# A change to a kernel

A Trainium2 kernel in raw Bass. Each change is traced through the code before it is run; then its result is given, and at the end why.

## The inputs

From the reference program:

~~~python
D_MODEL = 1024
BATCH = 1
SEQ = 1024
DEPTH = 1
DEC_BATCH = 8
DEC_SEQ = 1
PAST_LEN = 8192
PAGE_SIZE = 128
N_META = 16
EPS = 1e-6
GDN_HEADS = 4
GDN_DK = 128
GDN_DV = 128
GDN_CHUNK = 64
CONV_W = 4
GDN_QK_W = GDN_HEADS * GDN_DK
GDN_V_W = GDN_HEADS * GDN_DV
CONV_CH = 2 * GDN_QK_W + GDN_V_W
DA_HEADS = 4
DA_DQK = 64
DA_DV = 2 * DA_DQK
DA_QK_W = DA_HEADS * 2 * DA_DQK
DA_V_W = DA_HEADS * DA_DV
ROPE_DIM = DA_DQK // 4
ROPE_THETA = 500000.0
Q_BLOCK = 128
MIX_W = GDN_V_W + DA_V_W
PROJ_W = CONV_CH + GDN_V_W + 2 * GDN_HEADS + 2 * DA_QK_W + DA_V_W
N_GROUPS = 4
EXPERTS_PER_GROUP = 8
N_EXPERTS = N_GROUPS * EXPERTS_PER_GROUP
TOP_K = 2
D_EXPERT = 256
kernel_name = 'hymba_gdn_diffattn_hmoe_step'
~~~

The reference program's inputs, by name, type and shape:

~~~text
x_prompt: float32 [1, 1024, 1024]
x_sample: float32 [8, 1, 1024]
cache_k: float32 [1, 640, 128, 4, 128]
cache_v: float32 [1, 640, 128, 4, 128]
state_conv: float32 [1, 8, 3, 1536]
state_gdn: float32 [1, 8, 4, 128, 128]
page_table: int32 [8, 64]
meta_tokens: float32 [16, 1024]
w_norm_mix: float32 [1, 1024]
w_in: float32 [1, 1024, 3592]
w_conv: float32 [1, 4, 1536]
a_log: float32 [1, 4]
dt_bias: float32 [1, 4]
w_gnorm: float32 [1, 128]
lambda_q1: float32 [1, 64]
lambda_k1: float32 [1, 64]
lambda_q2: float32 [1, 64]
lambda_k2: float32 [1, 64]
w_subln: float32 [1, 128]
w_out: float32 [1, 1024, 1024]
w_norm_ffn: float32 [1, 1024]
w_group: float32 [1, 1024, 4]
w_expert: float32 [1, 1024, 32]
w_gate: float32 [1, 32, 1024, 256]
w_up: float32 [1, 32, 1024, 256]
w_down: float32 [1, 32, 256, 1024]
w_final: float32 [1024]
~~~

## The kernel

This version passes the check below. Parts that the changes do not touch are left out, as marked.

~~~python
import math
from contextlib import ExitStack, contextmanager
from dataclasses import dataclass
import numpy as np
import concourse.bass as bass
from concourse import mybir
F32 = mybir.dt.float32
I32 = mybir.dt.int32
BF16 = mybir.dt.bfloat16
U32 = mybir.dt.uint32
ALU = mybir.AluOpType
ACT = mybir.ActivationFunctionType
AX_X = mybir.AxisListType.X
# ... lines 14 to 18 left out
BS = 8
ROWS = LP + BS
TILES = -(-ROWS // P)
# ... lines 22 to 25 left out
DQ = 64
# ... lines 27 to 32 left out
C_DK = C_DQ + H * 2 * DQ
C_DV = C_DK + H * 2 * DQ
PROJ_W = C_DV + H * DV
HALF = DQ // 4 // 2
ROPE_THETA = 500000.0
PAST, PAGE = 8192, 128
N_PAGES = PAST // PAGE
# ... lines 40 to 62 left out
        self.eng, self.sem, self.per, self.base, self.n = eng, sem, per, 0, 0
# ... lines 64 to 82 left out
        last = times if step == 2 else 1.0
        ch.link(v.tensor_tensor(tmp, y, y, ALU.mult))
        ch.link(v.scalar_tensor_tensor(tmp, tmp, -0.5 * last, x, ALU.mult, ALU.mult))
        ch.link(v.scalar_tensor_tensor(y, tmp, 1.5 * last, y, ALU.add, ALU.mult))
def bc(ap, *shape):
    return ap.to_broadcast(list(shape))
CHUNK = 4
CHUNKS = N_PAGES // CHUNK
RING = 4
COLS = ((C_DQ, 512), (C_DK, 512), (C_DV, 512), (C_A, 2 * H), (0, 512), (512, 512), (1024, 512), (C_Z, 512))
LAST = TILES - 1
UNITS = [(0, LAST), (1, LAST)] + [(n, t) for n in range(2) for t in range(LAST)] + [(n, t) for n in range(2, len(COLS)) for t in (LAST, *range(LAST))]
TILE_ORDER = (LAST, *range(LAST))
FIRST_UNITS = 4
V_LAG = CHUNKS + 6
STEPS = BS * CHUNKS
UNIT_STEPS = STEPS - 4
def units_of(j):
    def begun(j):
        return min(len(UNITS), FIRST_UNITS + (j * (len(UNITS) - FIRST_UNITS)) // UNIT_STEPS)
    return range(begun(j), begun(j + 1))
PLACES = {"pd_vals": 0, "pd_w": 8192, "pd_vn": 12352, "pd_o": 13376, "pd_keys": 13888, "pd_q": 22080, "pd_xT": 26176, "pd_w_in": 35392,
          "pd_out": 43584, "pd_x": 45632, "pd_xn": 47680, "pd_w_norm": 48704, "pd_s": 49728, "pd_e": 50768, "pd_kn": 51288, "pd_zero": 51800,
          "gd_odp": 0, "gd_od": 512, "gd_dsq": 640, "gd_w_sub": 768, "gd_s1": 896, "gd_r1": 897, "gd_r2": 898,
          "gd_th": 13888, "gd_qkv": 15424, "gd_z": 18496, "gd_zt": 19008, "gd_zs": 19520, "gd_ug": 20544, "gd_kb": 21056, "gd_dt": 21568,
          "gd_vb": 22080, "gd_kbg": 23104, "gd_kw": 24128, "gd_dtu": 25152, "gd_osq": 25664,
          "gd_w_conv": 26176, "gd_egrow": 32320, "gd_kT": 33856, "gd_qT": 34368, "gd_kbT": 34880, "gd_cs": 35392, "gd_TT": 41536,
          "gd_LT": 43584, "gd_prod": 44608, "gd_nwT": 45120, "gd_qgT": 45632, "gd_qkT": 46656, "gd_u": 47680, "gd_low": 48192, "gd_on": 48704,
          "gd_levels": 49728, "gd_upper": 50624, "gd_ones": 50752, "gd_pairs_t": 50880, "gd_w_gn": 51008, "gd_S": 51288,
          "gd_ab": 51800, "gd_ga": 51872, "gd_gb": 51908, "gd_gc": 51944, "gd_gate": 51980, "gd_beta": 52016, "gd_beta_v": 52052, "gd_gu": 52088, "gd_bu": 52124,
          "gd_ss": 52160, "gd_rn": 52184, "gd_rt": 52196, "gd_gcol": 52208, "gd_glast": 52212, "gd_glg": 52216, "gd_eg": 52220, "gd_egl": 52224,
          "gd_a_log": 52228, "gd_dt_bias": 52232, "gd_rowmask": 52236, "gd_qk_scale": 51136}
RAM = 52256
def placed(ram, name, shape):
    at, n = PLACES[name], math.prod(shape[1:])
    flat = ram[0:shape[0], at:at + n]
    if len(shape) == 2:
        return flat
    dims = [f"d{i}" for i in range(len(shape) - 1)]
    return flat.rearrange(f"p ({' '.join(dims)}) -> p {' '.join(dims)}", **{d: n for d, n in zip(dims[1:], shape[2:])})
@dataclass
class Decoded:
# ... lines 125 to 130 stand in the diff
    pv_done: object
    o_copied: object
    o_stored: object
    sample_out: object
def project_and_decode(nc, ps, A, keep, ident, ctx, own, ram):
    def sb(n, s, d=F32):
        return ctx.enter_context(nc.sbuf_tensor("pd_" + n, s, d))
    def at(n, s):
        return placed(ram, "pd_" + n, s)
    def sem(n):
        return own("pd_" + n)
    def kept(n):
        return keep.enter_context(nc.semaphore("pd_" + n))
    HW = H * P
    C = 2 * H
    WP = 32
    NP1 = N_PAGES + 1
    NU = len(UNITS)
    NW, NO = 2, 4
    w_norm = at("w_norm", [P, D])
    x = at("x", [P, 2, D])
    xn = at("xn", [P, D])
    squares = ps[:, 2:4, :]
    sq, rs = sb("sq", [P, TILES]), sb("rs", [P, 2])
    xT = at("xT", [P, TILES, D])
    w_in = at("w_in", [P, NW, KD, 512])
    out = at("out", [P, NO, 512])
    zero = at("zero", [24, (CONV_W - 1) * PROJ_W // 24])
    pages, lane = sb("pages", [P, STEPS], I32), sb("lane", [P, STEPS], I32)
    keys, vals = at("keys", [P, RING, CHUNK, HW]), at("vals", [P, RING, CHUNK, HW])
    q, kn, vn = at("q", [P, BS, HW]), at("kn", [P, HW]), at("vn", [P, 2, HW])
    first, coef = sb("first", [P, 1]), sb("coef", [P, 2])
    s, e = at("s", [P, 2, NP1, C]), at("e", [P, NP1, C])
    w = at("w", [P, 2, NP1, WP])
    m, mx, l, lt, r = (sb(n, [P, C]) for n in ("m", "mx", "l", "lt", "r"))
    o = at("o", [P, HW])
    early = vals[:, RING - 1].rearrange("p a c -> p (a c)")
    qk_s, rot = early[0:BS, 0:2 * HW], early[0:BS, 1024:1536].rearrange("p (i c j) -> p i c j", i=4, j=HALF)
    lams, lprod = early[:, 1536:1792].rearrange("p (i j) -> p i j", i=4), early[:, 1792:1920].rearrange("p (i j) -> p i j", i=2)
    cos, sin = early[0:BS, 1920:1928], early[0:BS, 1928:1936]
    lsum, lexp = early[:, 1936:1938], early[:, 1938:1940]
    w_loaded = [sem(f"w_loaded{i}") for i in range(len(COLS))]
    c_loaded, d_loaded = sem("c_loaded"), sem("d_loaded")
    x_loaded = [sem("x_loaded0"), sem("x_loaded1")]
    cleared, zeroed = sem("cleared"), kept("zeroed")
    sq_ready, steps = sem("sq_ready"), sem("dve_steps")
    xn_ready, xnT_ready, xT_ready = sem("xn_ready"), sem("xnT_ready"), sem("xT_ready")
    mm_done, evac = sem("mm_done"), sem("evac")
    stored = [sem(f"stored{i}") for i in range(NO)]
# ... lines 180 to 190 stand in the diff
    def decode_sp(sp):
        def load_x(k):
            if k >= 2:
                sp.wait_ge(xn_ready, k - 1)
            sp.dma_start(x[:, k % 2, :], A["x"][TILE_ORDER[k] * P:(TILE_ORDER[k] + 1) * P, :]).then_inc(x_loaded[k % 2], 16)
        def load_w(n):
            c, wd = COLS[n]
            sp.dma_start(w_in[:, n % NW, :, 0:wd], A["w_in"][:, c:c + wd].rearrange("(c p) n -> p c n", p=P)).then_inc(w_loaded[n], 16)
        def store(u):
            (n, t), (c, wd) = UNITS[u], COLS[UNITS[u][0]]
            sp.wait_ge(evac, u + 1)
            sp.dma_start(A["proj"][t * P + CONV_W - 1:(t + 1) * P + CONV_W - 1, c:c + wd], out[:, u % NO, 0:wd]).then_inc(stored[u % NO], 16)
        load_x(0)
        sp.dma_start(ident[:], A["ident"]).then_inc(c_loaded, 16)
        sp.dma_start(w_norm[:], A["w_norm_mix"].partition_broadcast(P)).then_inc(c_loaded, 16)
        load_w(0)
        load_x(1)
        for dst, src in [(lane[:], A["lane"])] + \
                        [(pages[g * P // CHUNK:(g + 1) * P // CHUNK, :], A["page_table"][g, :].partition_broadcast(P // CHUNK)) for g in range(CHUNK)]:
            sp.dma_start(dst, src).then_inc(d_loaded, 16)
        load_w(1)
        for dst, src in [(cos[:], A["cos_s"]), (sin[:], A["sin_s"]), (first[:], A["first"])] + \
                        [(lams[:, i, :], A[n].partition_broadcast(P)) for i, n in enumerate(("lambda_q1", "lambda_q2", "lambda_k1", "lambda_k2"))]:
            sp.dma_start(dst, src).then_inc(d_loaded, 16)
        load_x(2)
        load_x(3)
        store(0)
        store(1)
        sp.wait_ge(stored[0], 16)
        sp.wait_ge(stored[1], 16)
        sp.dma_start(qk_s[:], A["proj"][row0:row0 + BS, C_DQ:C_DQ + 2 * HW]).then_inc(qk_loaded, 16)
        load_x(4)
        sp.wait_ge(rot_ready, 1)
        sp.dma_start(A["q_s"], qk_s[:, 0:HW]).then_inc(pre_stored, 16)
        sp.dma_start(A["s_k"], qk_s[:, HW:2 * HW]).then_inc(pre_stored, 16)
        sp.wait_ge(pre_stored, 32)
        sp.dma_start(q[:].rearrange("p b c -> p (b c)"), A["q_s"].rearrange("b c -> (b c)").partition_broadcast(P)).then_inc(q_loaded, 16)
        for k in range(5, TILES):
            load_x(k)
        sp.wait_ge(lam_ready, 3)
        sp.dma_start(A["coef"], coef[:]).then_inc(out_done, 16)
        sp.wait_ge(nulled, 1)
        sp.dma_start(kn[0:1, :], A["s_k"][0:1, :]).then_inc(new_loaded, 16)
        u = 2
        for j in range(STEPS + V_LAG):
            for u1 in units_of(j):
                while u <= u1 - 1:
                    store(u)
                    if u + 1 < NU and UNITS[u + 1][0] != UNITS[u][0] and UNITS[u + 1][0] + 1 < len(COLS) and UNITS[u + 1][0] >= 1:
                        sp.wait_ge(mm_done, u + 1)
                        load_w(UNITS[u + 1][0] + 1)
                    if UNITS[u] == (2, LAST):
                        sp.wait_ge(stored[u % NO], stores_before(u))
                        sp.dma_start(A["s_v"], A["proj"][row0:row0 + BS, C_DV:C_DV + HW]).then_inc(out_done, 16)
                        sp.wait_ge(out_done, 32)
                    u += 1
            b = (j - V_LAG) // CHUNKS
            if j >= V_LAG and (j - V_LAG) % CHUNKS == 11:
                if b >= 2:
                    sp.wait_ge(pv_done, b - 1)
                sp.dma_start(vn[0:1, b % 2, :], A["s_v"][b:b + 1, :]).then_inc(vn_loaded[b % 2], 16)
            b = j // CHUNKS
            if j < STEPS and j % CHUNKS == 1 and b:
                sp.wait_ge(kn_used, b)
                sp.dma_start(kn[0:1, :], A["s_k"][b:b + 1, :]).then_inc(new_loaded, 16)
        while u < NU:
            store(u)
            u += 1
        for i in range(NO):
            sp.wait_ge(stored[i], 16 * (NU // NO))
        sp.wait_ge(out_done, 32)
    def decode_pool(pool):
        pool.memset(zero[:], 0.0).then_inc(cleared, 1)
        pool.wait_ge(cleared, 1)
        pool.dma_start(A["proj"][0:CONV_W - 1, :].rearrange("i n -> (i n)").rearrange("(p n) -> p n", p=24), zero[:]).then_inc(zeroed, 16)
# ... lines 266 to 271 stand in the diff
        def values_of(j):
            if j >= RING:
                pool.wait_ge(v_used, j - RING + 1)
            pool.indirect_dma_start(out=vals[:, j % RING].rearrange("p a c -> p (a c)"), out_offset=None,
                                    in_=A["cache_v"].rearrange("g (l a) c -> (g l) (a c)", a=CHUNK),
                                    in_offset=bass.IndirectOffsetOnAxis(ap=pages[:, j:j + 1], axis=0)).then_inc(v_loaded[j % RING], 16)
        pool.wait_ge(pages_ready, 1)
        for j in range(RING):
            keys_of(j)
        for j in range(RING - 1):
            values_of(j)
        pool.wait_ge(pre_stored, 32)
        pool.wait_ge(lam_ready, 3)
        values_of(RING - 1)
        for j in range(STEPS + V_LAG):
            if j + RING < STEPS:
                keys_of(j + RING)
            if RING <= j - V_LAG + RING < STEPS:
                values_of(j - V_LAG + RING)
            b = j // CHUNKS
            if j < STEPS and j % CHUNKS == CHUNKS - 1:
                pool.wait_ge(m_ready, b + 1)
                pool.partition_all_reduce(mx[:], m[:], P, bass.bass_isa.ReduceOp.max).then_inc(mx_ready, 1)
            b = (j - 3) // CHUNKS
            if 0 <= b < BS and (j - 3) % CHUNKS == CHUNKS - 1:
                pool.wait_ge(l_ready, b + 1)
                pool.partition_all_reduce(lt[:], l[:], P, bass.bass_isa.ReduceOp.add).then_inc(lt_ready, 1)
        pool.wait_ge(zeroed, 16)
    def sample_out(act, b):
        act.wait_ge(pv_done, b + 1)
        if b:
            act.wait_ge(o_stored, 16 * H * b)
        act.activation(o[:], ps[:, 2 + b % 2, :], ACT.Copy).then_inc(o_copied, 1)
        act.wait_ge(o_copied, b + 1)
        for h in range(H):
            act.dma_start(A["o_s"][b * H + h, :, :], o[h:P:WP, h * DV:(h + 1) * DV]).then_inc(o_stored, 16)
    def decode_act(act):
        def square(k):
            act.wait_ge(x_loaded[k % 2], 16 * (k // 2 + 1))
            if k:
                act.wait_ge(sq_ready, k)
            act.activation(squares, x[:, k % 2, :].rearrange("p (a b) -> p a b", a=2), ACT.Square, accum_out=sq[:, k:k + 1]).then_inc(sq_ready, 1)
        def copy_xT(k):
            act.wait_ge(xnT_ready, k + 1)
            act.activation(xT[:, TILE_ORDER[k], :].rearrange("p (a b) -> p a b", a=2), ps[:, 0:2, :], ACT.Copy).then_inc(xT_ready, 1)
        def copy_out(u):
            wd = COLS[UNITS[u][0]][1]
            act.wait_ge(mm_done, u + 1)
# ... lines 320 to 325 stand in the diff
        square(2)
        copy_xT(1)
        copy_out(0)
        square(3)
        copy_out(1)
        square(4)
        copy_xT(2)
        act.wait_ge(lam_ready, 1)
        act.activation(lexp[:], lsum[:], ACT.Exp).then_inc(lam_ready, 1)
        for k in range(5, TILES):
            square(k)
# ... lines 337 to 346 stand in the diff
            if 0 <= b < BS and (j - 2) % CHUNKS == CHUNKS - 1:
                act.wait_ge(s_ready, b + 1)
                act.activation(e[:], s[:, b % 2], ACT.Exp, scale=DQ ** -0.5).then_inc(e_ready, 1)
            b = (j - V_LAG) // CHUNKS
            if j >= V_LAG and (j - V_LAG) % CHUNKS == CHUNKS - 1 and b < BS - 1:
                sample_out(act, b)
    def decode_dve(dve):
        v = nc.vector
        ch = Chain(dve, steps, 0)
        def norm(k):
            dve.wait_ge(sq_ready, k + 1)
            rsqrt(nc, ch, rs[:, 0:1], sq[:, k:k + 1], rs[:, 1:2], 1.0 / D, EPS)
            if k:
                dve.wait_ge(xnT_ready, k)
            v.scalar_tensor_tensor(xn[:], x[:, k % 2, :], rs[:, 0:1], w_norm[:], ALU.mult, ALU.mult).then_inc(xn_ready, 1)
        dve.wait_ge(c_loaded, 32)
        norm(0)
        ch.done(v.memset(w[:], 0.0))
        ch.done(v.memset(vn[:], 0.0))
        v.memset(kn[:], 0.0).then_inc(nulled, 1)
        norm(1)
        dve.wait_ge(d_loaded, 16 * (5 + 7))
        v.scalar_tensor_tensor(pages[:], pages[:], P // CHUNK, lane[:], ALU.mult, ALU.add).then_inc(pages_ready, 1)
        norm(2)
        ch.link(v.tensor_tensor(lprod[:], lams[:, 0:2, :], lams[:, 2:4, :], ALU.mult))
        v.tensor_reduce(lsum[:], lprod[:], AX_X, ALU.add).then_inc(lam_ready, 1)
        norm(3)
        dve.wait_ge(qk_loaded, 16)
        xq = qk_s[:].rearrange("p (c j) -> p c j", j=DQ)
        x1, x2 = xq[:, :, 0:HALF], xq[:, :, HALF:2 * HALF]
        cb, sb_ = (bc(a[:].rearrange("p (o j) -> p o j", o=1), BS, 16, HALF) for a in (cos, sin))
        ch.done(v.tensor_tensor(rot[:, 0], x1, cb, ALU.mult))
        ch.done(v.tensor_tensor(rot[:, 1], x2, sb_, ALU.mult))
        ch.done(v.tensor_tensor(rot[:, 2], x2, cb, ALU.mult))
        ch.link(v.tensor_tensor(rot[:, 3], x1, sb_, ALU.mult))
        ch.done(v.tensor_tensor(x1, rot[:, 0], rot[:, 1], ALU.subtract))
        ch.done(v.tensor_tensor(x2, rot[:, 2], rot[:, 3], ALU.add))
        ch.sync()
        dve.sem_inc(rot_ready, 1)
        norm(4)
        dve.wait_ge(lam_ready, 2)
        ch.done(v.memset(coef[:, 0:1], 1.0))
        ch.link(v.tensor_tensor(coef[:, 1:2], lexp[:, 1:2], lexp[:, 0:1], ALU.subtract))
        v.tensor_scalar(coef[:, 1:2], coef[:, 1:2], -LAM_INIT, None, ALU.add).then_inc(lam_ready, 1)
        def keys_times_query(j):
            dve.wait_ge(k_loaded[j % RING], 16 * (j // RING + 1))
            b = j // CHUNKS
            v.tensor_tensor(keys[:, j % RING], keys[:, j % RING], bc(q[:, b:b + 1, :], P, CHUNK, HW), ALU.mult).then_inc(k_mult, 1)
        def score(j):
            b, i = j // CHUNKS, j % CHUNKS
# ... lines 397 to 403 stand in the diff
            v.tensor_reduce(s[:, b % 2, N_PAGES, :], kn[:].rearrange("p (c j) -> p c j", j=DQ), AX_X, ALU.add).then_inc(kn_used, 1)
            dve.wait_ge(kn_used, b + 1)
# ... lines 406 to 411 stand in the diff
        def shift(b):
            dve.wait_ge(mx_ready, b + 1)
            v.tensor_tensor(s[:, b % 2], s[:, b % 2], bc(mx[:].rearrange("p (o c) -> p o c", o=1), P, NP1, C), ALU.subtract).then_inc(s_ready, 1)
        def total(b):
            dve.wait_ge(e_ready, b + 1)
            if b:
                dve.wait_ge(lt_ready, b)
            v.tensor_reduce(l[:], e[:].rearrange("p g c -> p c g"), AX_X, ALU.add).then_inc(l_ready, 1)
        def weights(b):
            dve.wait_ge(lt_ready, b + 1)
            ch.link(v.reciprocal(r[:], lt[:]))
            ch.link(v.tensor_tensor(r[:].rearrange("p (h c) -> p h c", c=2), r[:].rearrange("p (h c) -> p h c", c=2), bc(coef[:].rearrange("p (o c) -> p o c", o=1), P, H, 2), ALU.mult))
            ch.link(v.tensor_tensor(e[:], e[:], bc(r[:].rearrange("p (o c) -> p o c", o=1), P, NP1, C), ALU.mult))
            if b >= 2:
                dve.wait_ge(pv_done, b - 1)
            e2 = e[:].rearrange("p g (h c) -> p g h c", c=2)
            v.tensor_tensor(w[:, b % 2, :, 0:H], e2[:, :, :, 0], e2[:, :, :, 1], ALU.add).then_inc(w_ready, 1)
            dve.wait_ge(w_ready, b + 1)
        dve.wait_ge(lam_ready, 3)
        ch.sync()
        dve.wait_ge(q_loaded, 16)
        keys_times_query(0)
        for j in range(STEPS + 6):
            b, i = j // CHUNKS, j % CHUNKS
            if j + 1 < STEPS:
                keys_times_query(j + 1)
            if j < STEPS:
                score(j)
            if 5 + j < TILES:
                norm(5 + j)
            if i == CHUNKS - 3 and b < BS:
                new_key(b)
            if i == CHUNKS - 1 and b < BS:
                maximum(b)
            if i == 1 and b:
                shift(b - 1)
            if i == 2 and b:
                total(b - 1)
            if i == 5 and b:
                weights(b - 1)
    def decode_pe(pe):
# ... lines 453 to 456 left out
            for c in range(KD):
                last = pe.transpose(ps[:, c // 4, (c % 4) * P:(c % 4 + 1) * P], xn[:, c * P:(c + 1) * P], ident[:])
            last.then_inc(xnT_ready, 1)
        def unit(u):
            (n, t), wd = UNITS[u], COLS[UNITS[u][0]][1]
            pe.wait_ge(w_loaded[n], 16)
            if n < 2:
                pe.wait_ge(xT_ready, TILE_ORDER.index(t) + 1)
            if u >= 4:
                pe.wait_ge(evac, u - 3)
            for c in range(KD):
                last = pe.matmul(ps[:, 4 + u % 4, 0:wd], xT[:, t, c * P:(c + 1) * P], w_in[:, n % NW, c, 0:wd], start=(c == 0), stop=(c == KD - 1))
            last.then_inc(mm_done, 1)
        def weigh(j):
            b, i = j // CHUNKS, j % CHUNKS
            if i == 0:
                pe.wait_ge(w_ready, b + 1)
                if b >= 2:
                    pe.wait_ge(o_copied, b - 1)
            pe.wait_ge(v_loaded[j % RING], 16 * (j // RING + 1))
            for a in range(CHUNK):
                last = pe.matmul(ps[WP * a:WP * (a + 1), 2 + b % 2, :], w[:, b % 2, CHUNK * i + a, :], vals[:, j % RING, a, :],
                                 start=(i == 0), stop=(i == CHUNKS - 1 and a > 0))
            last.then_inc(v_used, 1)
            if i == CHUNKS - 1:
                pe.wait_ge(vn_loaded[b % 2], 16 * (b // 2 + 1))
                pe.matmul(ps[0:WP, 2 + b % 2, :], w[:, b % 2, N_PAGES, :], vn[:, b % 2, :], start=False, stop=True).then_inc(pv_done, 1)
        pe.wait_ge(c_loaded, 32)
        turn(0)
        turn(1)
        unit(0)
        unit(1)
        turn(2)
        for k in range(3, TILES):
            turn(k)
            if k < 5:
                unit(k - 1)
        for j in range(STEPS + V_LAG):
            for u in units_of(j):
# ... lines 496 to 502 stand in the diff
    def at(n, s):
        return placed(ram, "gd_" + n, s)
    def sem(n):
        return own("gd_" + n)
    def kept(n):
        return keep.enter_context(nc.semaphore("gd_" + n))
    HP = [P, H, P]
    HW = H * P
    upper, ones = at("upper", [P, P]), at("ones", [P, P])
    levels, pairs_t = at("levels", [P, 7, P]), at("pairs_t", [P, P])
    w_conv = at("w_conv", [P, CONV_W, CONV_CH])
    w_gn = at("w_gn", [P, DV])
    rowmask = at("rowmask", [P, TILES])
    a_log, dt_bias = at("a_log", [P, H]), at("dt_bias", [P, H])
    ab = at("ab", [P, TILES, 2 * H])
    ga, gb, gc = at("ga", [P, TILES, H]), at("gb", [P, TILES, H]), at("gc", [P, TILES, H])
    gate, beta, beta_v = at("gate", [P, TILES, H]), at("beta", [P, TILES, H]), at("beta_v", [P, TILES, H])
    gu, bu = at("gu", [P, TILES, H]), at("bu", [P, TILES, H])
    cs, th = at("cs", [P, CONV_W, CONV_CH]), at("th", [P, CONV_CH])
    qkv = at("qkv", [P, 2, 3, HW])
    ss, rn, rt = at("ss", [P, 2, 3 * H]), at("rn", [P, 3 * H]), at("rt", [P, 3 * H])
    gcol, glast, glg, eg, egl = (at(n, [P, H]) for n in ("gcol", "glast", "glg", "eg", "egl"))
    egrow = at("egrow", [P, 3, H, P])
    ug, dt, dtu = at("ug", HP), at("dt", HP), at("dtu", HP)
    kb, kT, qT, kbT = at("kb", HP), at("kT", HP), at("qT", HP), at("kbT", HP)
    vb, kbg, kw, qgT, qkT, LT = (at(n, [P, 2, H, P]) for n in ("vb", "kbg", "kw", "qgT", "qkT", "LT"))
    TT = at("TT", [P, 2, 2, H, P])
    prod, nwT, u, S = at("prod", HP), at("nwT", HP), at("u", HP), at("S", HP)
    qk_scale = at("qk_scale", [P, 2 * H])
    osq, on = at("osq", HP), at("on", [P, 2, H, P])
    z, zt, zs = at("z", [P, HW]), at("zt", [P, HW]), at("zs", [P, 2, HW])
    low = at("low", HP)
    odp = at("odp", [BS * H, CHUNK, DV])
    od, dsq, w_sub = at("od", [BS * H, DV]), at("dsq", [BS * H, DV]), at("w_sub", [BS * H, DV])
    s1, r1, r2 = at("s1", [BS * H, 1]), at("r1", [BS * H, 1]), at("r2", [BS * H, 1])
    g_loaded, w_loaded, c_loaded, od_loaded, od_ready = sem("g_loaded"), sem("w_loaded"), sem("c_loaded"), sem("od_loaded"), sem("od_ready")
    cs_loaded, z_loaded = sem("cs_loaded"), sem("z_loaded")
    gate_a, gate_b, gate_c = sem("gate_exp"), sem("gate_log"), sem("gates_ready")
    dsteps, asteps, psteps = sem("dve_steps"), sem("act_steps"), sem("pool_steps")
# ... lines 542 to 544 left out
        sem(n) for n in ("glg_ready", "egl_ready", "kb_ready", "vb_ready", "kbg_ready", "kw_ready", "dtu_ready", "qg_ready"))
    turned_ps, turned_ready, kk_ps, lt_ready, qk_done, L_ps, t0_ready = (
        sem(n) for n in ("turned_ps", "turned_ready", "kk_ps", "lt_ready", "qk_done", "L_ps", "t0_ready"))
    p_ps, p_ready, d_ps, t_ready = sem("p_ps"), sem("p_ready"), sem("d_ps"), sem("t_ready")
    w_ps, nw_ready, u_ps, u_ready, o_ps, s_ps, s_ready = (sem(n) for n in ("w_ps", "nw_ready", "u_ps", "u_ready", "o_ps", "s_ps", "s_ready"))
    osq_ready, o_read, zt_ready, zs_ready, on_ready, rn_ready, t1_ready = (sem(n) for n in ("osq_ready", "o_read", "zt_ready", "zs_ready", "on_ready", "rn_ready", "t1_ready"))
    on_stored, out_done = kept("on_stored"), sem("out_done")
    GROW, GCOL = 1, 2
    KT_PS, QT_PS, KBT_PS, KK_PS, QK_PS, L_PS = 0, 2, 1, 0, 2, 1
    D0, W_PS, U_PS, P_PS = 3, 5, 6, 7
    O_PS, S_PS = W_PS, U_PS
    def bank(b):
        return ps[:, b, :].rearrange("p (h j) -> p h j", h=H)
    def there(t):
        return 0 <= t < TILES
    def per_head(a, t):
        return bc(a[:, t:t + 1, :].rearrange("p t (h o) -> p (t h) o", o=1), *HP)
    def columns(a):
        return bc(a[:].rearrange("p (h o) -> p h o", o=1), *HP)
    def matrix(a):
        return bc(a.rearrange("p (o j) -> p o j", o=1), *HP)
    def gdn_sp(sp):
        sp.wait_ge(decode.zeroed, 16)
        for dst, src in ((ab[:], A["proj"][CONV_W - 1:CONV_W - 1 + RPAD, C_A:C_A + 2 * H].rearrange("(t p) c -> p t c", p=P)),
                         (rowmask[:], A["rowmask"]),
                         (a_log[:], A["a_log"].partition_broadcast(P)),
                         (dt_bias[:], A["dt_bias"].partition_broadcast(P))):
            sp.dma_start(dst, src).then_inc(g_loaded, 16)
        sp.wait_ge(decode.mm_done, len(UNITS))
        sp.dma_start(w_conv[:].rearrange("p i c -> p (i c)"), A["w_conv"].rearrange("i c -> (i c)").partition_broadcast(P)).then_inc(w_loaded, 16)
        def load_cs(t):
            if t:
                sp.wait_ge(cs_loaded, 64 * t)
                sp.wait_ge(qkv_ready, t)
            for i in range(CONV_W):
                sp.dma_start(cs[:, i, :], A["proj"][t * P + i:(t + 1) * P + i, 0:CONV_CH]).then_inc(cs_loaded, 16)
        def load_z(t):
            if t:
                sp.wait_ge(zs_ready, t)
            sp.dma_start(z[:], A["proj"][t * P + CONV_W - 1:(t + 1) * P + CONV_W - 1, C_Z:C_Z + HW]).then_inc(z_loaded, 16)
        load_cs(0)
        sp.wait_ge(decode.w_ready, BS)
        for dst, src in ((upper[:], A["upper"]), (ones[:], A["ones"]), (levels[:], A["levels"]), (pairs_t[:], A["pairs_t"]),
# ... lines 588 to 593 stand in the diff
                load_cs(t + 2)
            if there(t - 2):
                sp.wait_ge(on_ready, H * (t - 1))
                if t > 2:
                    sp.wait_ge(on_stored, 16 * (t - 2))
                sp.dma_start(A["mix"][(t - 2) * P:(t - 1) * P, 0:HW], on[:, t % 2].rearrange("p h j -> p (h j)")).then_inc(on_stored, 16)
            if t >= 0 and there(t + 1):
                load_z(t + 1)
            if t == 2:
                sp.wait_ge(decode.o_stored, 16 * H * BS)
                sp.dma_start(odp[:], A["o_s"]).then_inc(od_loaded, 16)
                sp.dma_start(w_sub[:], A["w_subln"].partition_broadcast(BS * H)).then_inc(od_loaded, 16)
        sp.wait_ge(od_ready, 1)
        for b in range(BS):
            sp.dma_start(A["mix"][LP + b, HW:2 * HW].rearrange("(h j) -> h j", h=H), od[b * H:(b + 1) * H, :]).then_inc(out_done, 16)
        sp.wait_ge(s_ready, 4 * TILES)
        sp.dma_start(A["p_gdn"].rearrange("h k v -> k h v"), S[:]).then_inc(out_done, 16)
        last = TILES - 1
        r0 = LP - last * P
        sp.dma_start(A["gates_s"][0], gu[r0:r0 + BS, last, :]).then_inc(out_done, 16)
        sp.dma_start(A["gates_s"][1], bu[r0:r0 + BS, last, :]).then_inc(out_done, 16)
        sp.wait_ge(out_done, 48 + 16 * BS)
        sp.wait_ge(on_stored, 16 * TILES)
    def gdn_pool(pool):
        ch = Chain(pool, psteps, 0)
        pool.wait_ge(c_loaded, 80)
        pool.wait_ge(gate_c, 1)
        def key_times_beta(t):
            pool.wait_ge(qk_ready, 2 * H * (t + 1))
            if t:
                pool.wait_ge(turned_ps, 3 * t)
                pool.wait_ge(kbg_ready, t)
            pool.tensor_tensor(kb[:], qkv[:, t % 2, 1, :].rearrange("p (h j) -> p h j", h=H), per_head(beta, t), ALU.mult).then_inc(kb_ready, 1)
        def gate_z(t):
            pool.wait_ge(zt_ready, t + 1)
            if t >= 2:
                pool.wait_ge(o_read, t - 1)
            ch.link(pool.tensor_tensor(zs[:, t % 2, :], zt[:], z[:], ALU.mult))
            ch.link(pool.tensor_tensor(zs[:, t % 2, :], zs[:, t % 2, :], z[:], ALU.add))
# ... lines 633 to 664 left out
    def gdn_act(act):
# ... lines 666 to 680 left out
        def cumulated(t):
# ... lines 682 to 685 left out
            for h in range(H):
                act.activation(ug[:, h, :], upper[:], ACT.Copy, scale=gate[:, t, h:h + 1]).then_inc(ug_ready, 1)
        def square_qk(t):
# ... lines 689 to 691 left out
            for i in range(2 * H):
                act.activation(th[:, i * P:(i + 1) * P], qkv[:, t % 2, i // H, i % H * P:(i % H + 1) * P], ACT.Square, scale=0.5, accum_out=ss[:, t % 2, i:i + 1]).then_inc(sq_ready, 1)
        def normed(t):
            act.wait_ge(rn_ready, t + 1)
            act.wait_ge(sq_ready, 2 * H * (t + 1))
            for i in range(2 * H):
                part = qkv[:, t % 2, i // H, i % H * P:(i % H + 1) * P]
                act.activation(part, part, ACT.Copy, scale=rn[:, i:i + 1]).then_inc(qk_ready, 1)
        def out_normed(t):
            act.wait_ge(rn_ready, t + 4)
            act.wait_ge(o_read, t + 1)
            for h in range(H):
                act.activation(on[:, t % 2, h, :], on[:, t % 2, h, :], ACT.Copy, scale=rn[:, 2 * H + h:2 * H + h + 1]).then_inc(on_ready, 1)
        def minus_w(t):
# ... lines 706 to 708 left out
            act.activation(nwT[:], bank(W_PS), ACT.Copy, scale=-1.0).then_inc(nw_ready, 1)
        def decays(t):
# ... lines 711 to 717 left out
            act.activation(gcol[:], ps[:, GCOL, 0:H], ACT.Copy).then_inc(gcol_ready, 1)
            act.activation(glast[:].rearrange("p (h o) -> p h o", o=1), bank(GROW)[:, :, P - 1:P], ACT.Copy).then_inc(gcol_ready, 1)
# ... lines 720 to 730 left out
        def copy_u(t):
# ... lines 732 to 734 left out
            act.activation(u[:], bank(U_PS), ACT.Copy).then_inc(u_ready, 1)
# ... lines 736 to 740 left out
        def square_o(t):
# ... lines 742 to 746 left out
            for h in range(H):
                act.activation(osq[:, h, :], bank(O_PS)[:, h, :], ACT.Square, scale=DV ** -0.5, accum_out=ss[:, (t + 1) % 2, 2 * H + h:2 * H + h + 1]).then_inc(osq_ready, 1)
        def copy_turned(t):
# ... lines 750 to 752 left out
            for i, (dst, b) in enumerate(((kT, KT_PS), (qT, QT_PS), (kbT, KBT_PS))):
                act.wait_ge(turned_ps, 3 * t + i + 1)
                act.activation(dst[:], bank(b), ACT.Copy).then_inc(turned_ready, 1)
# ... lines 756 to 760 left out
        for t in range(-2, TILES + 2):
# ... lines 762 to 770 left out
            if t == -1:
                decode.sample_out(act, BS - 1)
# ... lines 773 to 787 left out
    def gdn_dve(dve):
# ... lines 789 to 811 left out
        def sample_norm():
# ... lines 813 to 817 left out
            ch.link(v.tensor_reduce(s1[:], dsq[:], AX_X, ALU.add))
# ... lines 819 to 948 left out
    def gdn_pe(pe):
        pe.wait_ge(c_loaded, 80)
        pe.wait_ge(gate_c, 1)
        pe.wait_ge(decode.evac, len(UNITS))
        pe.wait_ge(decode.o_copied, BS - 1)
# ... lines 954 to 996 left out
        def merge(t, l):
            pe.wait_ge(p_ready, 6 * t + l)
            if l == 1:
                pe.wait_ge(t1_ready, t + 1)
                if t == 0:
                    pe.wait_ge(decode.o_copied, BS)
# ... lines 1003 to 1079 left out
        done, decode_sp, decode_pool, decode_act, decode_dve, decode_pe = project_and_decode(nc, ps, A, keep, ident, ctx, own, ram)
# ... lines 1081 to 1102 left out
def phase_sample_gdn(nc, ps, A, keep, ident, arena, all_qk):
    N = BS * H
    with ExitStack() as ctx, own_semaphores(nc) as own:
        def sb(n, s, d=F32):
            return ctx.enter_context(nc.sbuf_tensor("sg_" + n, s, d))
        def sem(n):
            return own("sg_" + n)
# ... lines 1110 to 1136 left out
        with nc.Block() as block:
# ... lines 1138 to 1173 left out
            def _(act):
# ... lines 1175 to 1180 left out
                act.activation(kq[:, :, 0], ps[:, 0, 0:N], ACT.Copy).then_inc(turned_sb, 1)
                act.activation(kq[:, :, 1], ps[:, 1, 0:N], ACT.Copy).then_inc(turned_sb, 1)
                act.wait_ge(diag_ready, 2)
                act.activation(eb[:], ps[:, 2, 0:N], ACT.Copy).then_inc(turned_sb, 1)
                act.wait_ge(ks_ps, 1)
                act.activation(colT[:], ps[:, 3, 0:2 * N].rearrange("p (i c) -> p c i", c=2), ACT.Copy).then_inc(ks_sb, 1)
            @block.vector
            def _(dve):
# ... lines 1189 to 1200 left out
                ch.link(v.tensor_reduce(ss[:], sq[:], AX_X, ALU.add))
# ... lines 1202 to 1211 left out
                x = all_qk[:].rearrange("p t (c j) -> p t c j", j=DQ)
# ... lines 1213 to 1223 left out
                ch.link(v.tensor_reduce(qk[:], osq[:], AX_X, ALU.add))
# ... lines 1225 to 1234 left out
                for i in range(4):
                    dve.wait_ge(outer, 2 * i + 2)
                    part = state[:, i * N // 4:(i + 1) * N // 4, :].rearrange("p (c i) j -> p c (i j)", c=2)
                    v.tensor_tensor(part, part, ps[:, 2 * i:2 * i + 2, :], ALU.add).then_inc(state_ready, 1)
                    if i == 0:
                        ch.link(v.tensor_tensor(osq[:], o[:], o[:], ALU.mult))
                        ch.link(v.tensor_reduce(s1[:], osq[:], AX_X, ALU.add))
# ... lines 1242 to 1268 left out
def phase_attention_and_mix(nc, ps, A, keep, ident, arena, x2, w_out, w_row, d_row, rows_of, slot_c, wt, gu_loaded):
    qk = x2
    with ExitStack() as ctx, own_semaphores(nc) as own:
        def sb(n, s, d=F32):
            return ctx.enter_context(nc.sbuf_tensor("am_" + n, s, d))
        def sem(n):
            return own("am_" + n)
        def kept(n):
            return keep.enter_context(nc.semaphore("am_" + n))
        HW = H * DV
# ... lines 1279 to 1306 left out
        slot_i, part_i, part = sb("slot_i", [P, TILES * 2], I32), sb("part_i", [P, 2, TILES * 2], I32), sb("part", [P, 2, TILES * 2])
# ... lines 1308 to 1314 left out
        s_ps, max_ready, e_ready, w_ready = sem("s_ps"), sem("max_ready"), sem("e_ready"), sem("w_ready")
# ... lines 1316 to 1342 left out
        with nc.Block() as block:
# ... lines 1344 to 1380 left out
            def _(pool):
# ... lines 1382 to 1387 left out
                pool.wait_ge(w_ready, NU)
# ... lines 1389 to 1393 left out
            def _(act):
                def exp(n, c):
# ... lines 1396 to 1398 left out
                    if n:
                        act.wait_ge(w_ready, n)
                    act.activation(prob[:, c, 0:wd], score_columns(c, 0, wd), ACT.Exp, bias=nmax[:, c:c + 1],
                                   accum_out=sums[:, c:c + 1]).then_inc(e_ready, 1)
                def half_copied(dst, bank, i, done):
                    act.activation(dst[:, i * 512:(i + 1) * 512], ps[:, bank, :], ACT.Copy).then_inc(done, 1)
                def mix_part(k, h):
                    if h == 0 and is_tile(k - 2):
# ... lines 1407 to 1410 left out
                        act.activation(squares[:], x2[:, A_ORDER[k - 2], :], ACT.Square, accum_out=sq[:, k - 2:k - 1]).then_inc(sq_ready, 1)
# ... lines 1412 to 1418 left out
                    if h == 2 and is_tile(k - 3):
                        act.wait_ge(g_in, 2 * (k - 3) + 1)
                        act.activation(gx[:], lg[:, 0:G], ACT.Exp, bias=ngm[:], accum_out=gs[:]).then_inc(g_out, 1)
# ... lines 1422 to 1426 left out
                for t in range(TILES):
                    act.wait_ge(kq_ps, t + 1)
                    act.activation(KT[:, :, t * P:(t + 1) * P], ps[:, turn_banks(t), :].rearrange("p (h j) -> p h j", h=H), ACT.Copy).then_inc(kT_ready, 1)
                for n in range(-1, NU):
                    for i in range(max(2, len(groups[n])) if n >= 0 else 2):
                        if n >= 0 and i < len(groups[n]):
# ... lines 1433 to 1435 left out
                            act.activation(wT[:, g % 2, 0:(j1 - j0) * P], ps[:, W_PS, 0:(j1 - j0) * P], ACT.Copy).then_inc(wT_ready, 1)
# ... lines 1437 to 1441 left out
                    if h == H - 1:
# ... lines 1443 to 1446 left out
                        act.activation(av[:, 0:heads, :], ps[:, AV_PS, 0:heads * DV].rearrange("p (h j) -> p h j", h=heads), ACT.Copy).then_inc(av_copied, 1)
# ... lines 1448 to 1453 left out
            def _(dve):
# ... lines 1455 to 1457 left out
                for t in range(TILES):
                    dve.wait_ge(kq_ps, t + 1)
                    v.tensor_scalar(qT[:, :, t * P:(t + 1) * P], ps[:, turn_banks(t) + 1, :].rearrange("p (h j) -> p h j", h=H), DQ ** -0.5, None, ALU.mult).then_inc(qT_ready, 1)
                dve.wait_ge(loaded, 16 * 3)
                v.tensor_copy(causal_b[:], causal[:]).then_inc(mask_ready, 1)
                def maximum(n, c):
                    k, t, h = units[n]
                    dve.wait_ge(s_ps, 2 * n + c + 1)
                    v.tensor_reduce(nmax[:, c:c + 1], score_columns(c, 0, (t + 1) * P), AX_X, ALU.max, negate=True).then_inc(max_ready, 1)
                def weights(n):
                    wd = (units[n][1] + 1) * P
                    dve.wait_ge(e_ready, 2 * n + 2)
# ... lines 1470 to 1474 left out
                    v.scalar_tensor_tensor(w[:, n % 2, 0:wd], prob[:, 0, 0:wd], rcp[:, 0:1], w[:, n % 2, 0:wd], ALU.mult, ALU.add).then_inc(w_ready, 1)
                def norm_first():
                    dve.wait_ge(osq_ready, 1)
                    ch.link(v.tensor_reduce(ss[:, 0:1], osq[:, 0:1, :], AX_X, ALU.add))
                    rsqrt(nc, ch, rn[:, 0:1], ss[:, 0:1], rt[:, 0:1], 1.0 / DV, EPS, times=1.0 - LAM_INIT)
                    v.scalar_tensor_tensor(ao_first[:], av[:, 0, :], rn[:, 0:1], w_sub[:], ALU.mult, ALU.mult).then_inc(ao_ready, 1)
                def norm(k):
                    dve.wait_ge(osq_ready, k + 1)
                    ch.link(v.tensor_reduce(ss[:], osq[:], AX_X, ALU.add))
# ... lines 1484 to 1584 left out
                ch.link(v.tensor_reduce(ownr[:], le_cmp, AX_X, ALU.add))
# ... lines 1586 to 1597 left out
                ch.link(v.tensor_reduce(slot[:], pick[:], AX_X, ALU.add))
# ... lines 1599 to 1603 left out
                ch.link(v.tensor_copy(part[:], part_i[:]))
                numbers = bc(tile_no[:].rearrange("p (o j) -> p o j", o=1), P, TILES * 2, ST)
                ch.done(v.tensor_tensor(at_tile, bc(part[:, 0, :].rearrange("p (n o) -> p n o", o=1), P, TILES * 2, ST), numbers, ALU.is_equal))
                ch.link(v.tensor_tensor(at_place, bc(part[:, 1, :].rearrange("p (n o) -> p n o", o=1), P, TILES * 2, ST), numbers, ALU.is_equal))
# ... lines 1608 to 1616 left out
            def _(pe):
# ... lines 1618 to 1628 left out
                def scores_first():
                    t = A_ORDER[0]
                    wd = (t + 1) * P
                    for k0 in range(0, wd, 512):
                        k1 = min(k0 + 512, wd)
                        for h in range(H):
                            for c in range(2):
                                pe.matmul(score_columns(c, k0, k1)[h * SHARE:(h + 1) * SHARE, :], qT[DQ * c:DQ * (c + 1), h, t * P:t * P + SHARE], KT[DQ * c:DQ * (c + 1), h, k0:k1],
# ... lines 1637 to 1641 left out
                def scores(n):
                    k, t, h = units[n]
                    wd = (t + 1) * P
                    if n:
                        pe.wait_ge(e_ready, 2 * n)
                    for k0 in range(0, wd, 512):
                        k1 = min(k0 + 512, wd)
                        for c in range(2):
                            pe.matmul(score_columns(c, k0, k1), qT[DQ * c:DQ * (c + 1), h, t * P:(t + 1) * P], KT[DQ * c:DQ * (c + 1), h, k0:k1],
# ... lines 1651 to 1685 left out
                def turn_mix(m):
                    if m == 0:
                        pe.wait_ge(e_ready, 2)
# ... lines 1689 to 1742 left out
                for n, (k, t, h) in enumerate(units):
# ... lines 1744 to 1746 left out
                    pe.wait_ge(w_ready, n + 1)
# ... lines 1748 to 1780 left out
def phase_experts(nc, ps, A, keep, ident, arena, w_row, d_row, rows_of, gu_loaded):
    with ExitStack() as ctx, own_semaphores(nc) as own:
        def sb(n, s, d=F32):
            return ctx.enter_context(nc.sbuf_tensor("ex_" + n, s, d))
        def sem(n):
            return own("ex_" + n)
# ... lines 1787 to 1803 left out
        with nc.Block() as block:
# ... lines 1805 to 1857 left out
            def _(act):
                def copy_x(j):
# ... lines 1860 to 1862 left out
                    act.activation(xT[:, j % 2, :].rearrange("p (a b) -> p a b", a=2), ps[:, 0:2, :], ACT.Copy).then_inc(xT_ready, 1)
# ... lines 1864 to 1871 left out
                for j in range(PAIRS):
# ... lines 1873 to 1879 left out
                    act.activation(y[:, j % 2, 0:512], ps[:, 4, :], ACT.Copy).then_inc(y0_ready, 1)
# ... lines 1881 to 1951 left out
def phase_combine(nc, ps, A, keep, x2, slots, wt):
    with ExitStack() as ctx, own_semaphores(nc) as own:
        def sb(n, s, d=F32):
            return ctx.enter_context(nc.sbuf_tensor("co_" + n, s, d))
        def sem(n):
            return own("co_" + n)
# ... lines 1958 to 1968 left out
        with nc.Block() as block:
# ... lines 1970 to 1985 left out
            def _(act):
                for t in range(TILES):
# ... lines 1988 to 1990 left out
                    act.activation(squares[:], x2[:, t, :], ACT.Square, accum_out=sq[:, t:t + 1]).then_inc(sq_ready, 1)
# ... lines 1992 to 2011 left out
SCRATCH = {"proj": (RPAD + CONV_W - 1, PROJ_W), "mix": (RPAD, 2 * H * DV), "gates_s": (2, BS, H),
           "rows_s": (3, BS, H * DK), "q_s": (BS, H * DV), "coef": (P, 2), "o_s": (BS * H, CHUNK, DV),
# ... lines 2014 to 2035 left out
def constants():
# ... lines 2037 to 2060 left out
    c["lane"] = np.ascontiguousarray(np.broadcast_to((r % (P // CHUNK)).astype(np.int32)[:, None], (P, BS * CHUNKS)))
# ... lines 2062 to 2069 left out
def kernel(**inputs):
# ... lines 2071 to 2076 left out
    arrays = {
# ... lines 2078 to 2082 left out
        "cache_k": i["cache_k"][0].reshape(-1, PAGE, H * 2 * DQ), "cache_v": i["cache_v"][0].reshape(-1, PAGE, H * DV),
        "page_table": i["page_table"].reshape(BS * CHUNKS, CHUNK).T, "w_out": i["w_out"][0], "w_norm_ffn": i["w_norm_ffn"][0],
# ... lines 2085 to 2100 left out
    return (o["y"][N_META:LP].reshape(1, SEQ, D), o["y"][LP:ROWS].reshape(BS, 1, D),
            o["p_conv"].reshape(1, 1, CONV_W - 1, CONV_CH), o["p_gdn"].reshape(1, 1, H, DK, DV),
            o["p_k"].reshape(1, 1, LP, H, 2 * DQ), o["p_v"].reshape(1, 1, LP, H, DV),
            o["s_conv"].reshape(1, BS, CONV_W - 1, CONV_CH), o["s_gdn"].reshape(1, BS, H, DK, DV),
            o["s_k"].reshape(1, BS, 1, H, 2 * DQ), o["s_v"].reshape(1, BS, 1, H, DV))
~~~

## The check

Each version is built for the chip and then run in the instruction-level simulator with its race detector on. The run must end, and the outputs must be finite and agree with the reference within bounds. A version can fail by a data race, a semaphore race, a deadlock, NaN or inf, wrong values, a read of memory that it has not written, or a refusal by the build. The simulator fills memory that was never written with NaN and refuses most reads of bytes that still belong to an earlier tile.

## Change 1, to the kernel above

~~~diff
--- before.py
+++ after.py
@@ -125,6 +125,7 @@
     mm_done: object
     evac: object
     k_used: object
+    k_summed: object
     w_ready: object
     kn_used: object
     zeroed: object
@@ -180,11 +181,11 @@
     qk_loaded, rot_ready, pre_stored, q_loaded, lam_ready = (sem(n) for n in ("qk_loaded", "rot_ready", "pre_stored", "q_loaded", "lam_ready"))
     new_loaded, vn_loaded, out_done, nulled = sem("new_loaded"), [sem("vn_loaded0"), sem("vn_loaded1")], sem("out_done"), sem("nulled")
     k_loaded, v_loaded = [kept(f"k_loaded{i}") for i in range(RING)], [kept(f"v_loaded{i}") for i in range(RING)]
-    pages_ready, k_mult, k_used, v_used = sem("pages_ready"), sem("k_mult"), sem("k_used"), sem("v_used")
+    pages_ready, k_mult, k_used, k_summed, v_used = sem("pages_ready"), sem("k_mult"), sem("k_used"), sem("k_summed"), sem("v_used")
     kn_used, dsteps = sem("kn_used"), sem("dsteps")
     m_ready, mx_ready, s_ready, e_ready, l_ready, lt_ready = (sem(n) for n in ("m_ready", "mx_ready", "s_ready", "e_ready", "l_ready", "lt_ready"))
     w_ready, pv_done, o_copied, o_stored = sem("w_ready"), sem("pv_done"), sem("o_copied"), sem("o_stored")
-    N_PRE = 6 + CHUNK + 4
+    DVE_PAGES = CHUNK - 1
     row0 = CONV_W - 1 + LP
     def stores_before(u):
         return 16 * (u // NO + 1)
@@ -266,6 +267,7 @@
         def keys_of(j):
             if j >= RING:
                 pool.wait_ge(k_used, j - RING + 1)
+                pool.wait_ge(k_summed, j - RING + 1)
             pool.indirect_dma_start(out=keys[:, j % RING].rearrange("p a c -> p (a c)"), out_offset=None,
                                     in_=A["cache_k"].rearrange("g (l a) c -> (g l) (a c)", a=CHUNK),
                                     in_offset=bass.IndirectOffsetOnAxis(ap=pages[:, j:j + 1], axis=0)).then_inc(k_loaded[j % RING], 16)
@@ -320,6 +322,15 @@
             if u >= NO:
                 act.wait_ge(stored[u % NO], stores_before(u - NO))
             act.activation(out[:, u % NO, 0:wd], ps[:, 4 + u % 4, 0:wd], ACT.Copy).then_inc(evac, 1)
+        def sum_last_page(j):
+            b, i = j // CHUNKS, j % CHUNKS
+            act.wait_ge(k_mult, j + 1)
+            if i == 0 and b >= 2:
+                act.wait_ge(e_ready, b - 1)
+            for c in range(C):
+                part = keys[:, j % RING, DVE_PAGES, c * DQ:(c + 1) * DQ]
+                last = act.activation(part, part, ACT.Copy, accum_out=s[:, b % 2, CHUNK * i + DVE_PAGES, c:c + 1])
+            last.then_inc(k_summed, 1)
         square(0)
         square(1)
         copy_xT(0)
@@ -337,10 +348,13 @@
             copy_xT(k - 2)
             if k < 7:
                 copy_out(k - 3)
+            sum_last_page(k - 5)
         copy_xT(TILES - 2)
         copy_xT(TILES - 1)
         u = FIRST_UNITS
         for j in range(STEPS + V_LAG):
+            if TILES - 5 <= j < STEPS:
+                sum_last_page(j)
             for u in units_of(j):
                 copy_out(u)
             b = (j - 2) // CHUNKS
@@ -397,7 +411,7 @@
             dve.wait_ge(k_mult, j + 1)
             if i == 0 and b >= 2:
                 dve.wait_ge(e_ready, b - 1)
-            v.tensor_reduce(s[:, b % 2, CHUNK * i:CHUNK * (i + 1), :], keys[:, j % RING].rearrange("p a (c j) -> p a c j", j=DQ), AX_X, ALU.add).then_inc(k_used, 1)
+            v.tensor_reduce(s[:, b % 2, CHUNK * i:CHUNK * i + DVE_PAGES, :], keys[:, j % RING, 0:DVE_PAGES].rearrange("p a (c j) -> p a c j", j=DQ), AX_X, ALU.add).then_inc(k_used, 1)
         def new_key(b):
             dve.wait_ge(new_loaded, 16 * (b + 1))
             ch.link(v.tensor_tensor(kn[:], kn[:], q[:, b, :], ALU.mult))
@@ -406,6 +420,7 @@
             ch.link(v.tensor_scalar(s[:, b % 2, N_PAGES, :], s[:, b % 2, N_PAGES, :], first[:], None, ALU.add))
         def maximum(b):
             dve.wait_ge(k_used, CHUNKS * (b + 1))
+            dve.wait_ge(k_summed, CHUNKS * (b + 1))
             if b:
                 dve.wait_ge(mx_ready, b)
             v.tensor_reduce(m[:], s[:, b % 2].rearrange("p g c -> p c g"), AX_X, ALU.max).then_inc(m_ready, 1)
@@ -496,7 +511,7 @@
                 unit(u)
             if j >= V_LAG:
                 weigh(j - V_LAG)
-    done = Decoded(mm_done, evac, k_used, w_ready, kn_used, zeroed, pv_done, o_copied, o_stored, sample_out)
+    done = Decoded(mm_done, evac, k_used, k_summed, w_ready, kn_used, zeroed, pv_done, o_copied, o_stored, sample_out)
     return done, decode_sp, decode_pool, decode_act, decode_dve, decode_pe
 LEVELS = [6] * LAST + [max(1, (LP - LAST * P - 1).bit_length() - 1)]
 def recurrence(nc, ps, A, keep, ident, ctx, own, ram, decode):
@@ -588,6 +603,7 @@
                          (w_gn[:], A["w_gnorm"].partition_broadcast(P))):
             sp.dma_start(dst, src).then_inc(c_loaded, 16)
         sp.wait_ge(decode.k_used, STEPS)
+        sp.wait_ge(decode.k_summed, STEPS)
         load_z(0)
         for t in range(-1, TILES + 2):
             if there(t + 2):
~~~

### Trace

1. Hunks in order.
   - `Decoded` gains `k_summed` after `k_used`.
   - A semaphore `k_summed` is made, `N_PRE` goes, and `DVE_PAGES = CHUNK - 1` = 3 comes in.
   - Pool `keys_of` waits on `k_summed` too.
   - ACT gains `sum_last_page`: 8 in-place Copies over page 3 of a key slot, with `accum_out` into `s`.
   - It is called in the prologue with `k - 5` and in the main loop from `TILES - 5`.
   - DVE `score` covers pages 0 to 2.
   - `maximum` and the recurrence's SP wait on `k_summed`.
   - The `Decoded(...)` call passes it.

2. Constants. LP = 16 + 1024 = 1040 and ROWS = 1048, so TILES = 9. CHUNKS = 64/4 = 16 and STEPS = 128. The prologue has k = 5..8, giving `sum_last_page(0..3)`. The main loop gives 4..127. Every j is summed once, in order, so `k_summed` ends at 128, which is what `sp.wait_ge(decode.k_summed, STEPS)` asks for.

3. Names and shapes. The printed fields run `k_used, k_summed, w_ready, kn_used, zeroed`, and the call passes that order. C = 8 and DQ = 64 cover the 512 columns of a page. `s[:, b % 2, CHUNK * i + DVE_PAGES, c:c + 1]` is [P, 1]. The reduce output is [P, 3, 8] from [P, 3, 8, 64]. The columns 4i..4i+2 from DVE, 4i+3 from ACT and 64 from `new_key` fill all 65. No printed line uses `N_PRE` after its removal, and the `d_loaded` wait spells out `16 * (5 + 7)`. All operands are fp32 in SBUF, and ScalarE allows an accumulator output. An activation onto its own input addresses has a counterpart in `normed`, and the operation is elementwise, so each element is read before its own replacement.

4. Can ACT read page 3 before the product is there? `act.wait_ge(k_mult, j + 1)` follows the `.then_inc(k_mult, 1)` of `keys_times_query(j)`, which covers all four pages. DVE's `score` reads only pages 0 to 2, so ACT's in-place write meets no DVE read. The next multiply, j + 1, is in another slot.

5. Can a gather overwrite a slot that is still in use? `keys_of(4)` refills slot 0 and waits for `k_used` ≥ 1 and `k_summed` ≥ 1, which are both for j = 0. In the middle, `keys_of(20)` waits for 17 of each, so step 16 is finished. Each semaphore has one incrementing engine, in order, so other increments cannot satisfy these waits.

6. Only the last of the 8 activations increments. Does that cover the other seven? The increment fires when the instruction carrying it completes. The Trainium skill's PSUM page gives ScalarE a strict FIFO queue, while it states completion order in words only for matmuls; its ScalarE page says back-to-back ACTIVATEs overlap by about 93 ns. Elsewhere this kernel's ACT code increments per head, as in `ug_ready`, `sq_ready` and `qk_ready`, although some consumers wait for the full count. The eight here have equal shape and go through one pipeline. An earlier one finishing later would need an overtaking that a FIFO does not offer. The Trainium skill does not state the completion order outright, so this remains a residual risk of a reported race.

7. Reuse of `s`. For b ≥ 2 at i = 0, ACT waits for `e_ready` ≥ b − 1. For b = 2 that is the exponential of sample 0, issued by ACT at its step 17, well before step 32. That exponential waited for `s_ready`, so `maximum(0)` and `shift(0)` were over. `maximum(b)` waits for `k_summed` ≥ 16(b + 1), so all ACT columns are in before the reduction, and `shift` follows through `mx_ready`.

8. Does the prologue close a cycle? ACT at k = 5 runs `square(5)`, `copy_xT(3)`, `copy_out(2)`, then waits for `k_mult` ≥ 1. DVE gives that after `norm(4)`, `lam_ready` 3 and `q_loaded`. `square(4)`, `copy_out(1)` and the `lexp` activation all come earlier on ACT. SP issues q's load before `load_x(5)`, after `store(0)`, `store(1)` and `rot_ready`. The order holds.

9. Next trips. `norm(5)` is at DVE j = 0 and needs `square(5)`, issued before the first sum. `sum_last_page(1)` needs `k_mult` 2, given at DVE j = 0 ahead of `score(0)`. For k = 7, `copy_xT(5)` needs `norm(5)`, and `sum_last_page(2)` needs `k_mult` 3 from j = 1. For k = 8, the sum needs 4 from j = 2. DVE j = 3 multiplies keys 4, whose gather needs only `k_summed` 1. It then runs `norm(8)`, which feeds the final `copy_xT(8)`. `square(8)` was issued before `sum_last_page(3)`.

10. Main loop cycle? ACT step j waits for DVE step j − 1, which waits for the gather issued at Pool step j − 4. Pool's value gather there needs `v_used` j − 25, from PE step j − 4, whose units need earlier evacuations. At j = 15, DVE's `maximum(0)` waits for ACT step 15, which needs `k_mult` 16, given at DVE step 14. Pool's `keys_of(19)` at its step 15 needs `k_summed` 16, the same sum, and only then reaches `m_ready`. At ACT step 17, `sum_last_page(17)` needs `k_mult` 18 from DVE step 16, and the exponential then waits for `shift(0)` at DVE step 17. PE step 22 needs `w_ready` 1 from DVE step 21. Nothing points back.

11. Last trip. ACT step 127 needs `k_mult` 128, from DVE step 126. `maximum(7)` waits for 128 sums, and ACT has no later wait ahead of that sum. ACT's later steps only have `copy_out`, the last exponential and samples.

12. Overlay. Page 3 of the slots starts at 15424, 17472, 19520 and 21568, under `gd_qkv`, `gd_zs` and `gd_dt`. DVE's later work follows `maximum(7)`'s wait. `z` is loaded after SP's new wait; ACT's own sums precede its recurrence code, and Pool's `gate_z` follows `zt_ready` and the loaded `z`. The writers of `dt` are left out and are not guessed at.

13. Values. Copy with the accumulator gives the same 64-term fp32 sum, with scaling still at the exponential. Rounding order is the only difference, far below a meaningful change.

14. Weighing. No certain fault turned up. The riskiest new access is ACT's in-place Copy on the key ring against the next gather, closed by `pool.wait_ge(k_summed, j - RING + 1)`. Its weak point is the single increment on the eighth activation, which rests on ScalarE's in-order queue. The forecast is a pass, with a data race as the main alternative.

Verdict before the run: it passes the check (chance of passing: 77 in 100).

### Result

The version passed the check. It also gave the right result on a Trainium2 chip.

## Why change 1 passed

A near version deadlocked:

~~~text
DeadlockException: Deadlock detected!
simulate(): machine quiescent with 29 timeline(s) still parked — deadlock:
  core 0 I-105: parked on SemWait { wait: SyncWait { sync_type: semaphore, id: 120, ant_name: Some("pd_evac"), wait_mode: sem_ge_imm, wait_value: Some(5), wait_reg: None }, receive_overhead_ns: 0 }
  core 0 I-1897: parked on SemWait { wait: SyncWait { sync_type: semaphore, id: 117, ant_name: Some("pd_xnT_ready"), wait_mode: sem_ge_imm, wait_value: Some(9), wait_reg: None }, receive_overhead_ns: 8 }
[cut]
~~~

From that version to this one:

~~~diff
--- before.py
+++ after.py
@@ -349,9 +349,10 @@
             if k < 7:
                 copy_out(k - 3)
+            sum_last_page(k - 5)
         copy_xT(TILES - 2)
         copy_xT(TILES - 1)
         u = FIRST_UNITS
         for j in range(STEPS + V_LAG):
-            if j < STEPS:
+            if TILES - 5 <= j < STEPS:
                 sum_last_page(j)
             for u in units_of(j):
~~~

The easiest break was the prologue. `keys_of(4)` refills slot 0 only after `pool.wait_ge(k_summed, j - RING + 1)`, here 1. DVE reaches `keys_times_query(4)` at its step 3 and runs `norm(8)` after it in that same step. `norm(8)` feeds `turn(8)`, which gives `xnT_ready` 9, needed by ACT's `copy_xT(TILES - 1)`.

The added prologue line `sum_last_page(k - 5)` makes ACT issue sums 0 to 3 before that copy, so `k_summed` 1 does not depend on it. Sum 3 itself needs `k_mult` 4, from DVE step 2, before the point at issue.

The near version issued every sum in the main loop, after both final copies. There ACT waits for `norm(8)`, DVE for key gather 4, Pool for the first sum, and that sum stands behind ACT's wait. I-1897, parked on `pd_xnT_ready` at 9, is this `copy_xT(8)`: no other printed line waits for 9. I-105, on `pd_evac` at 5, is `store(4)`, a consequence, since `copy_out(4)` also comes later on ACT; `unit(8)`, the other printed wait for 5, stands behind the unfinished `turn(8)` on PE. `TILES - 5` then starts the main loop at sum 4, so none repeats.

The deciding rule, that no engine may wait for work queued behind it through others, follows from the code; the message confirms the deadlock and ACT's wait in it, while the waits of DVE and Pool are in the part cut.

The trace in hindsight. The forecast was right. Step 9 decided it: "DVE j = 3 multiplies keys 4, whose gather needs only `k_summed` 1. It then runs `norm(8)`", with sum 0 already issued. That is exactly the link missing in the near version, although step 14 named the ring overwrite as the riskiest access.

Step 11 is false in "ACT's later steps only have copy_out": `begun(124)` is already 72, all units, so the last `copy_out` is at step 123; after step 127 only the exponential at 129 and `sample_out(act, 6)` at 133 remain.

The result settles step 6's doubt for this run: the single increment on the eighth activation raised no race. Step 12 left the writers of `dt` open because those lines are not printed; no fault surfaced there.

To carry over. When a consumer moves to another engine and its semaphore gates a ring refill, check that its first instances are issued ahead of any wait on that engine which the refill, through other engines, must satisfy.
